# A change to a kernel

A Trainium2 kernel in raw Bass. Each change is traced through the code before it is run; then its result is given, and at the end why.

## The inputs

From the reference program:

~~~python
D_MODEL = 1024
BATCH = 1
SEQ = 512
DEPTH = 1
DEC_BATCH = 8
DEC_SEQ = 16
PAST_LEN = 1024
CHUNK = 64
CONV_W = 4
LRU_WIDTH = 1024
LRU_HEADS = 8
LRU_BLOCK = LRU_WIDTH // LRU_HEADS
LRU_C = 8.0
D_INNER = 2 * D_MODEL
SSD_HEAD_DIM = 64
SSD_HEADS = D_INNER // SSD_HEAD_DIM
SSD_GROUPS = 4
HEADS_PER_GROUP = SSD_HEADS // SSD_GROUPS
D_STATE = 128
SSD_CONV_DIM = D_INNER + 2 * SSD_GROUPS * D_STATE
N_BRANCH = 2
FFN_DIM = 2816
EPS = 1e-6
IN_COLS = 2 * LRU_WIDTH + D_INNER + SSD_CONV_DIM + SSD_HEADS + N_BRANCH * D_MODEL
kernel_name = 'hybrid_rglru_ssd_macaron_stream_step'
~~~

The reference program's inputs, by name, type and shape:

~~~text
x_prompt: float32 [1, 512, 1024]
x_sample: float32 [8, 16, 1024]
state_lru_conv: float32 [1, 8, 3, 1024]
state_lru_h: float32 [1, 8, 1024]
state_ssd_conv: float32 [1, 8, 3, 3072]
state_ssd_h: float32 [1, 8, 32, 64, 128]
norm_ffn1_g: float32 [1, 1024]
ffn1_w_up: float32 [1, 1024, 5632]
ffn1_w_down: float32 [1, 2816, 1024]
norm_mix_g: float32 [1, 1024]
w_in: float32 [1, 1024, 9248]
b_gate: float32 [1, 2048]
lru_conv_w: float32 [1, 4, 1024]
lru_conv_b: float32 [1, 1024]
lru_w_rg: float32 [1, 8, 128, 128]
lru_b_rg: float32 [1, 1024]
lru_w_ig: float32 [1, 8, 128, 128]
lru_b_ig: float32 [1, 1024]
lru_lambda: float32 [1, 1024]
ssd_conv_w: float32 [1, 4, 3072]
ssd_conv_b: float32 [1, 3072]
ssd_dt_bias: float32 [1, 32]
ssd_A_log: float32 [1, 32]
ssd_D: float32 [1, 32]
ssd_norm_g: float32 [1, 2048]
w_br_lru: float32 [1, 1024, 1024]
w_br_ssd: float32 [1, 2048, 1024]
w_out: float32 [1, 1024, 1024]
norm_ffn2_g: float32 [1, 1024]
ffn2_w_up: float32 [1, 1024, 5632]
ffn2_w_down: float32 [1, 2816, 1024]
norm_final_g: float32 [1024]
~~~

## The kernel

This version passes the check below. Parts that the changes do not touch are left out, as marked.

~~~python
from contextlib import ExitStack
import concourse.bass as bass
from concourse import mybir
F32 = mybir.dt.float32
F32R = mybir.dt.float32r
ACT = mybir.ActivationFunctionType
ALU = mybir.AluOpType
P = 128
D_MODEL = 1024
SEQ, DEC_B, DEC_L = 512, 8, 16
TOK = SEQ + DEC_B * DEC_L
HALF = TOK // 2
KT = D_MODEL // P
NT = TOK // P
FFN = 2816
FFN_GROUPS = [8, 8, 6]
HEADS, HD, NS = 32, 64, 128
GROUPS, HPG = 4, 8
PAIRS = HPG // 2
# ... lines 20 to 22 left out
HIST = 3
BLOCKS, BLOCK = TOK // DEC_L, HIST + DEC_L
LAST = SEQ // DEC_L - 1
TAIL = HIST * (1 + DEC_B)
# ... lines 27 to 36 stand in the diff
C_G1, C_S3, C_S2, C_UP1 = range(1, 5)
# ... lines 38 to 44 stand in the diff
U_DT, O_DT = U_FFN1 + FFN_UNITS, O_FFN1 + FFN_UNITS
U_GL, O_GL = U_DT + 1, O_DT + 1
U_LRU, O_LRU = U_GL + 1, O_GL + 1
U_GRP, O_GRP = U_LRU + 2 * KT, O_LRU + 2 * KT
FILL = {0: ([("z", 0, 0), ("bl", 0)],
# ... lines 50 to 62 left out
GATE_AFTER = 2
# ... lines 64 to 70 left out
        before, beside, behind, beside_last, middle, late = FILL[g]
# ... lines 72 to 86 left out
U_AT, O_AT = {("gl", 0): U_GL}, {("gl", 0): O_GL}
U_OUT, O_OUT = U_GRP, O_GRP
for name, units, outs in mixer_order():
    U_AT[name], O_AT[name] = U_OUT, O_OUT
    U_OUT, O_OUT = U_OUT + units, O_OUT + outs
U_FFN2, O_FFN2 = U_OUT + KT, O_OUT + KT
U_END, O_FIN = U_FFN2 + FFN_UNITS, O_FFN2 + FFN_UNITS
TAIL_OUTS = 2
STACK = 4
TAIL_DMAS = 4 * STACK + 2
# ... lines 97 to 101 left out
V_LCW, V_BR, V_BI, V_LAM, V_NF1, V_NMIX, V_NF2, V_SNG, V_BG = (128 + x for x in (0, 32, 40, 48, 56, 64, 72, 80, 96))
# ... lines 103 to 122 left out
SEMAPHORES = """const x_half xin0 xin1 xin2 xin3 xin4 params w_in0 w_in1 w_hi_done w_lo_done out_ready out_free
sq_clear sq_done sq_part sq_added sq_summed ln_ready rs_act rs_step xn_done xh_done xl_done raw_v ff_th ff_s ff_hi ff_lo start_v start_a g1_in w_part0 w_part1 w_part2 w_part_hi w_part_lo g1_mm g1_cp hist_mm vec_mm
# ... lines 125 to 131 stand in the diff
def stacked(rows, c):
    return rows.rearrange("r (j c n) -> c r j n", c=STACK, n=P)[c]
# ... lines 134 to 137 left out
def layer(nc, x_prompt, x_sample, state_lru_conv, state_lru_h, state_ssd_conv, state_ssd_h,
# ... lines 139 to 145 left out
    with ctx:
        def sb(stack, name, shape, dt=F32):
            return stack.enter_context(nc.sbuf_tensor(name, shape, dt))
# ... lines 149 to 154 left out
        resid = sb(ctx, "resid", [P, KT, TOK])
# ... lines 156 to 164 left out
        x_hi = sb(ctx, "x_hi", [P, KT, TOK], F32R)
        x_lo = sb(ctx, "x_lo", [P, KT, TOK], F32R)
        w_raw = sb(ctx, "w_raw", [P, 2, KT, P])
        w_hi = sb(ctx, "w_hi", [P, 2, KT, P], F32R)
# ... lines 169 to 186 left out
        squares = sb(ctx, "squares", [P, 2, TOK])
        rstd = sb(ctx, "rstd", [P, TOK])
# ... lines 189 to 191 left out
        rvar = sb(ctx, "rvar", [P, TOK])
        xss = sb(ctx, "xss", [P, NT])
# ... lines 194 to 199 stand in the diff
            with ExitStack() as late:
                x_res = sb(late, "x_res", [P, KT, TOK])
# ... lines 202 to 207 left out
            ff_h = sb(sc, "ff_h", [P, TOK])
# ... lines 209 to 213 left out
            with ExitStack() as seven:
                s_hi = sb(seven, "s_hi", [P, 3, KH, P], F32R)
                t_hi = sb(seven, "t_hi", [P, 4, KH, HALF], F32R)
                with ExitStack() as over:
                    t_raw = sb(over, "t_raw", [P, 4, KH, HALF])
                t_lo = sb(seven, "t_lo", [P, 4, KH, HALF], F32R)
# ... lines 220 to 257 left out
            after = sb(sc, "after", [P, HPG, P])
# ... lines 259 to 264 left out
        pu = [ctx.enter_context(nc.psum_tensor(f"pu{i}", [P, 2, 512], F32)) for i in range(2)]
# ... lines 266 to 275 left out
        def v(col, n=1):
            return vec[:, bass.ds(col, n)]
        fin_at = (pn[1], pu[O_FIN % 2], pn[0], pu[(O_FIN - 1) % 2], pn[1])
        fin_sums = pu[(O_FIN - 1) % 2][:, 0, HALF:HALF + NT]
        def out(o):
            return pu[o % 2][:, :, 0:HALF]
# ... lines 282 to 287 left out
        def ffn_plan(u, o, ci):
            for gi, n in enumerate(FFN_GROUPS):
                ups = UP_UNITS[gi]
# ... lines 291 to 307 stand in the diff
            return squares[:, i, 0:KH * P].rearrange("p (k c) -> p k c", k=KH)
        block = ctx.enter_context(nc.Block())
        @block.sync
        def _(sp):
            def load(k, base, per, i, src, nk=KT, wide=False):
                side = (base + k) % 2
                if not (isinstance(i, int) and base + per * i + k < 2):
                    sp.wait_ge(s["w_lo_done"], per * i + (base + k - 1))
                dst = w_raw[:, side, 0:nk, :]
                if wide:
                    dst = w_raw[:, side, :, :].rearrange("p (k two) c -> p k (two c)", two=2)
                sp.dma_start(dst, src).then_inc(s[f"w_in{side}"], 16)
            def cols(w, c, k0=0, nk=KT, width=P):
                return w[k0 * P:(k0 + nk) * P, bass.ds(c, width)].rearrange("(k p) c -> p k c", p=P)
# ... lines 322 to 347 stand in the diff
                    tile0 += n
            for t in range(NT):
                src = x_prompt[0, t * P:(t + 1) * P, :] if t < NT - 1 else x_sample.rearrange("b l d -> (b l) d")
                sp.dma_start(x_rows[:, t, :], src).then_inc(s[f"xin{t}"], 16)
# ... lines 352 to 407 left out
        def _(pool):
# ... lines 409 to 571 left out
            pool.dma_start(lru_h_s[0].rearrange("b (k n) -> (b k) n", n=P), htail_rows[KT:, :]).then_inc(s["tails_out"], 16)
            pool.wait_ge(s["tails_out"], 16 * TAIL_DMAS)
        @block.tensor
        def _(pe):
            def open_out(o):
                if not (isinstance(o, int) and o < 2):
                    pe.wait_ge(s["out_free"], o - 1)
            def products(dst, side, tiles, hi, lo, ready=None, amid=None):
                n, at, ins = 3 * len(tiles), 0, None
                for k, c in tiles:
                    for w, a in ((w_hi, hi), (w_lo, hi), (w_hi, lo)):
                        if ready and w is w_hi and k >= ready[3]:
                            pe.wait_ge(s[ready[0 if a is hi else 1]], ready[2] + (k + 1))
                        for h in range(2):
                            ins = pe.matmul(dst[:, h, :], w[:, side, c, :], a[:, k, h * HALF:(h + 1) * HALF],
                                            start=(at == 0), stop=(at == n - 1))
                        at += 1
                    if amid and k in amid:
                        amid[k]()
                ins.then_inc(s["out_ready"], 1)
            def unit(ub, ob, per_u, per_o, i, hi, lo, nk=KT, ready=None, amid=None):
                pe.wait_ge(s["w_lo_done"], i * per_u + (ub + 1))
                open_out(i * per_o + ob)
                products(out(ob), ub % 2, [(t, t) for t in range(nk)], hi, lo, ready, amid)
            def norm_sum(sq_end):
                pe.wait_ge(s["sq_added"], sq_end)
                for h in range(2):
                    ins = pe.matmul(pn[0][:, h, 0:HALF], ones[:, :], rvar[:, h * HALF:(h + 1) * HALF],
                                    start=True, stop=True)
                ins.then_inc(s["sq_summed"], 1)
# ... lines 602 to 624 stand in the diff
                        for k in range(2):
                            unit(ud + k, od + k, 2, 2, i, mid_hi, mid_lo, n, ready=hidden if k == 0 else None)
                    if last:
# ... lines 628 to 649 stand in the diff
                    return lambda k: buf[:, side, k0 + k, :]
                def xt(buf, k0, h):
# ... lines 652 to 658 left out
                pe.wait_ge(s["st_lo"], CUT_PER * m + CUT_W1)
                if i == 0:
# ... lines 661 to 681 stand in the diff
                    ins = pe.matmul(fin_sums[:, t:t + 1], rvar[:, t * P:(t + 1) * P], ones[:, 0:1], start=True, stop=True)
                ins.then_inc(s["fin_sum"], 1)
            def last_unit(u, o, hi, lo, nk):
                pe.wait_ge(s["w_lo_done"], u + 1)
# ... lines 686 to 697 left out
            def first_unit():
                open_out(O_FFN1)
                dst = out(O_FFN1)
# ... lines 701 to 960 left out
        def _(act):
            def cut_weights(u, per, i):
                side = u % 2
                act.wait_ge(s[f"w_in{side}"], i * (8 * per) + 16 * (u // 2 + 1))
                act.activation(w_hi[:, side, :, :], w_raw[:, side, :, :], ACT.Copy).then_inc(s["w_hi_done"], 1)
            def take(u, o, per_u, per_o, i):
                act.wait_ge(s["out_ready"], i * per_o + (o + 1))
                cut_weights(u + 2, per_u, i)
# ... lines 969 to 982 left out
            def norm_cut(k):
                act.wait_ge(s["xn_done"], XN_MIX + k + 1)
                act.activation(act_hi[:, k, :], squares[:, k % 2, :], ACT.Copy).then_inc(s["xh_done"], 1)
            def ffn(u, o, ci, n_norm, mid_hi, final):
# ... lines 987 to 1012 stand in the diff
                    def down(i, k, ahead=True):
                        if ahead:
# ... lines 1015 to 1017 left out
                        if gi == len(FFN_GROUPS) - 1:
# ... lines 1019 to 1022 left out
                                               scale=v(i * 2 + (V_NFIN + k))).then_inc(s["fin_g"], 1)
# ... lines 1024 to 1042 stand in the diff
                        cut_s2(m)
                        down(KT // 2 - 1, 0, False)
# ... lines 1045 to 1052 left out
                    if last:
# ... lines 1054 to 1059 left out
                        for h in range(2):
                            part = slice(h * HALF, (h + 1) * HALF)
# ... lines 1062 to 1069 left out
            def cut_s2(m):
                act.wait_ge(s["st_sum"], SUM_PER * m + SUM_S2)
                act.activation(s_hi[:, 2, :, :], more_sums(0), ACT.Copy).then_inc(s["st_hi"], 1)
            def cut_w1(m):
                act.wait_ge(s[f"st_in{m % 2}"], 64 * (m // 2 + 1))
                act.activation(w_hi[:, side(m), :, :].rearrange("p (s k) c -> p s k c", s=2), raw_blocks(m)[0], ACT.Copy).then_inc(s["st_hi"], 1)
            def cut_s31(m):
                act.wait_ge(s["st_sum"], SUM_PER * m + SUM_A)
                act.activation(s_hi[:, 0:2, :, :].rearrange("p s k c -> p s (k c)"), s_raw[:, :, 0:KH * P], ACT.Copy).then_inc(s["st_hi"], 1)
            def cut_s4(m):
                act.wait_ge(s["st_sum"], SUM_PER * m + SUM_S4)
# ... lines 1081 to 1098 stand in the diff
                    act.wait_ge(s["st_u"], U_PER * m)
                act.activation(ff_g[:, HALF:TOK], g2, ACT.Copy).then_inc(s["st_c"], 1)
                q(Q6)
                act.activation(ff_g[:, 0:HALF], x, ACT.Copy).then_inc(s["st_c"], 1)
# ... lines 1103 to 1116 left out
                act.wait_ge(s["ff_s"], 2 * tile)
# ... lines 1118 to 1121 left out
            def token_root(part):
                cols = (slice(0, 2), slice(2, NT))[part]
# ... lines 1124 to 1148 left out
            def lru_decay():
                lam = vec[:, V_LAM:V_LAM + KT]
                act.wait_ge(s["start_v"], 1)
                act.activation(lam_t[:, 0, :], lam, ACT.Abs).then_inc(s["start_a"], 1)
                act.wait_ge(s["start_a"], 1)
                act.activation(lam_t[:, 1, :], lam_t[:, 0, :], ACT.Exp, scale=-1.0).then_inc(s["start_a"], 1)
                act.wait_ge(s["start_v"], 2)
                act.activation(lam_t[:, 3, :], lam_t[:, 2, :], ACT.Ln).then_inc(s["start_a"], 1)
# ... lines 1157 to 1458 left out
        def _(dve):
            def stt(dst, a, scalar, b, op0, op1):
                return dve.scalar_tensor_tensor(out=dst, in0=a, scalar=scalar, in1=b, op0=op0, op1=op1)
            def cut_weights(u, per, i):
                side = u % 2
                dve.wait_ge(s["w_hi_done"], i * per + (u + 1))
                dve.tensor_tensor(w_lo[:, side, :, :], w_raw[:, side, :, :], w_hi[:, side, :, :].bitcast(F32),
                                  ALU.subtract).then_inc(s["w_lo_done"], 1)
            def take(u, o, per_u, per_o, i, ahead=True):
                if ahead:
                    cut_weights(u + 2, per_u, i)
                dve.wait_ge(s["out_ready"], i * per_o + (o + 1))
# ... lines 1471 to 1479 left out
                def step(j, ins):
                    ins.then_inc(s["rs_step"], 1)
                    dve.wait_ge(s["rs_step"], n * 4 + j)
# ... lines 1483 to 1501 left out
            def scale_raw(o):
                dve.wait_ge(s["out_ready"], o + 1)
                dve.tensor_tensor(out(o), out(o), halves(rstd[:, :]), ALU.mult).then_inc(s["raw_v"], 1)
            def ffn(u, o, ci, n_norm, mid_hi, mid_lo, final):
                norm_scale(n_norm, 1.0 / D_MODEL)
# ... lines 1507 to 1515 stand in the diff
                        dve.wait_ge(s["ff_th"], i + (cc + 1))
# ... lines 1517 to 1567 stand in the diff
                        r = halves(feature_tile(resid, i * 2 + k))
                        stt(r, out(od + k), 0.25, r, ALU.mult, ALU.add).then_inc(s["out_free"], 1)
                        if gi == len(FFN_GROUPS) - 1:
                            add_square(i * 2 + ((SQ_FIN if final else SQ_MIX) + k), k)
                            if not final:
# ... lines 1573 to 1604 stand in the diff
                        add_blocks(m)
# ... lines 1606 to 1610 left out
                    else:
# ... lines 1612 to 1618 stand in the diff
                            for k in range(2):
                                down(i, k)
                    if last:
                        down(KT // 2 - 1, 0, False)
                        for h in range(2):
                            part = slice(h * HALF, (h + 1) * HALF)
# ... lines 1625 to 1633 left out
                            dve.tensor_tensor(rvar[:, part], rvar[:, part], squares[:, 1, part], ALU.add).then_inc(s["fin_add"], 1)
                            token_var(h)
            def add_blocks(m):
# ... lines 1637 to 1644 stand in the diff
                chained("st_sum", base, dve.tensor_tensor(pair_sums, both, w2[:, 1:2].to_broadcast([P, 2, KH, P]), ALU.add), SUM_A)
                chained("st_sum", base, dve.tensor_tensor(more_sums(0), sums(1), w1[:, 0], ALU.add), SUM_S2)
                dve.tensor_tensor(more_sums(1), more_sums(0), w1[:, 1], ALU.add).then_inc(s["st_sum"], 1)
            def cut_done(m, step):
                dve.wait_ge(s["st_hi"], CUT_PER * m + step)
            def cut_s2(m):
                cut_done(m, CUT_S2)
                dve.tensor_tensor(s_lo[:, 2, :, :], more_sums(0), s_hi[:, 2, :, :].bitcast(F32), ALU.subtract).then_inc(s["st_lo"], 1)
            def cut_w1(m):
                cut_done(m, CUT_W1)
                dve.tensor_tensor(w_lo[:, side(m), :, :].rearrange("p (s k) c -> p s k c", s=2), raw_blocks(m)[0],
                                  w_hi[:, side(m), :, :].bitcast(F32).rearrange("p (s k) c -> p s k c", s=2), ALU.subtract).then_inc(s["st_lo"], 1)
            def cut_s31(m):
                cut_done(m, CUT_S31)
                dve.tensor_tensor(s_lo[:, 0:2, :, :].rearrange("p s k c -> p s (k c)"), s_raw[:, :, 0:KH * P],
                                  s_hi[:, 0:2, :, :].bitcast(F32).rearrange("p s k c -> p s (k c)"), ALU.subtract).then_inc(s["st_lo"], 1)
            def cut_s4(m):
                cut_done(m, CUT_S4)
                dve.tensor_tensor(w_lo[:, side(m, 1), KH:KT, :], more_sums(1), w_hi[:, side(m, 1), KH:KT, :].bitcast(F32), ALU.subtract).then_inc(s["st_lo"], 1)
            def cut_w22(m):
                cut_done(m, CUT_W22)
                dve.tensor_tensor(w_lo[:, side(m, 1), 0:KH, :], raw_blocks(m)[1][:, 0], w_hi[:, side(m, 1), 0:KH, :].bitcast(F32), ALU.subtract).then_inc(s["st_lo"], 1)
            def seven_gate(m, tile):
                dve.wait_ge(s["ff_th"], tile + 1)
                dve.wait_ge(s["ff_s"], 2 * tile)
                stt(halves(ff_a[:, :]), halves(ff_t[:, :]), 1.0, banks(m)[1][:, :, 0:HALF], ALU.add, ALU.mult).then_inc(s["ff_s"], 1)
            def seven_out(m, tile):
                seven_gate(m, tile)
                dve.wait_ge(s["st_q"], Q_PER * m + Q4)
                dve.wait_ge(s["ff_s"], 2 * tile + 1)
                dve.wait_ge(s["ff_lo"], tile)
                stt(halves(ff_h[:, :]), halves(ff_a[:, :]), -1.0, banks(m)[0][:, :, 0:HALF], ALU.mult, ALU.mult).then_inc(s["ff_s"], 1)
# ... lines 1677 to 1689 stand in the diff
                else:
# ... lines 1691 to 1695 left out
                dve.tensor_tensor(x, x, ff_g[:, HALF:TOK], ALU.add).then_inc(s["st_u"], 1)
                dve.wait_ge(s["st_q"], Q_PER * m + Q3)
                dve.tensor_tensor(g2, g2, ff_g[:, 0:HALF], ALU.add).then_inc(s["st_u"], 1)
                if not end:
                    cut_s31(m + 1)
            def token_var(part):
                cols = (slice(0, 2), slice(2, NT))[part]
# ... lines 1703 to 1711 left out
            def chained(name, base, ins, j):
                ins.then_inc(s[name], 1)
                dve.wait_ge(s[name], base + j)
# ... lines 1715 to 1729 left out
            def first_rows():
                dve.wait_ge(s["hist_mm"], 1)
                dve.tensor_copy(tail[:, :, HIST:TAIL].rearrange("p (b c) w -> p b c w", b=2),
                                pn[1][:, :, 0:384].rearrange("p b (c w) -> p b c w", c=16))
                for two in range(2):
                    half = slice(two * HD, (two + 1) * HD)
                    dve.tensor_copy(d_skip[half, :], d_row[half, two::2])
                dve.wait_ge(s["vec_mm"], 1)
                dve.tensor_copy(h0_lru[:, :, :].rearrange("p k b -> p b k"), pn[0][:, 1, 0:KT * DEC_B].rearrange("p (b k) -> p b k", b=DEC_B))
                chained("start_v", 0, dve.tensor_copy(vec[:, :], pn[0][:, 0, 0:V_END]), 1)
# ... lines 1740 to 2204 left out
~~~

## The check

Each version is built for the chip and then run in the instruction-level simulator with its race detector on. The run must end, and the outputs must be finite and agree with the reference within bounds. A version can fail by a data race, a semaphore race, a deadlock, NaN or inf, wrong values, a read of memory that it has not written, or a refusal by the build. The simulator fills memory that was never written with NaN and refuses most reads of bytes that still belong to an earlier tile.

## Change 1, to the kernel above

~~~diff
--- before.py
+++ after.py
@@ -27,10 +27,11 @@
 EPS = 1e-6
 TINY = 1e-30
 GELU_C, GELU_A = 0.7978845608028654, 0.044715
-PLAIN = [8, 0, 0]
+PLAIN = [4, 0, 0]
 UP_UNITS = [2 * n for n in PLAIN]
-RUNS = tuple((f, gi) for f in range(2) for gi in range(len(FFN_GROUPS)) if not PLAIN[gi])
-RUN_AT = {run: sum(FFN_GROUPS[gi] for _, gi in RUNS[:n]) for n, run in enumerate(RUNS)}
+RUNS = tuple((f, gi) for f in range(2) for gi in range(len(FFN_GROUPS)))
+RUN_AT = {run: sum(FFN_GROUPS[gi] - PLAIN[gi] for _, gi in RUNS[:n]) for n, run in enumerate(RUNS)}
+SECOND = RUN_AT[1, 0]
 KH = KT // 2
 Q_PER, C_PER, SUM_PER, CUT_PER, U_PER = 7, 4, 3, 5, 2
 Q1, Q5, Q6, Q2, Q7, Q3, Q4 = range(1, 8)
@@ -38,7 +39,7 @@
 SUM_A, SUM_S2, SUM_S4 = range(1, 4)
 CUT_S2, CUT_W1, CUT_S31, CUT_S4, CUT_W22 = range(1, 6)
 U_UP2, U_GATE2 = 1, 2
-TN_AT = 2
+TN_ORDER = (0, 2, 1, 3)
 FFN_UNITS = sum(UP_UNITS) + 8 * len(FFN_GROUPS)
 PRE_OUTS = NT
 U_FFN1, O_FFN1 = 0, PRE_OUTS
@@ -125,7 +126,7 @@
 hist_in ext_in conv tail_in wg_in gates_mm lru_v lru_a htail_in spill e_out es_in0 es_in1 yl_hi_done yl_lo_done
 dt_v dt_a dt_p after_v da_in0 da_in1 xb_th xb_out z_th ssd_p ssd_a ssd_v bseq
 h0_in0 h0_in1 hs_step old_mm old_cp c_split fs_mm fs_cp ns_mm ns_v hs_out0 hs_out1 hp_mm hp_cp hp_out yz yn_hi_done yn_lo_done br_s gl_th gl_mul gl_out0 gl_out1 gl_in gl_next gl_last gs_add gs_out
-tn_x tn_t tn_v tn_hi tn_lo bn_v bn_hi bn_lo st_in0 st_in1 st_sum st_hi st_lo st_q st_c st_u
+xf_v tn_v tn_hi tn_lo x_read bn_hi bn_lo st_in0 st_in1 st_sum st_hi st_lo st_q st_c st_u
 ma_in0 ma_in1 ma_in2 ma_in3 mg_b mg_v mh_done ml_done reload tail_mm tail_cp tails_out fin_half fin_r fin_sq fin_add fin_g fin_sum fin_a fin_v y_a y_v y_dma""".split()
 def feature_tile(buf, i):
     return buf[:, bass.ds(i, 1), :].rearrange("p o n -> p (o n)")
@@ -194,6 +195,8 @@
         g1 = sb(ctx, "g1", [P, KT])
         with ExitStack() as sc:
             x_rows = sb(sc, "x_rows", [P, NT, D_MODEL])
+        with ExitStack() as over:
+            x_full = sb(over, "x_full", [P, 2, KT, TOK])
         act_hi = sb(ctx, "act_hi", [P, KT, TOK], F32R)
         act_lo = sb(ctx, "act_lo", [P, KT, TOK], F32R)
         with ExitStack() as sc:
@@ -291,17 +294,21 @@
                 yield gi, n, u, o, ci, u + ups, o + ups
                 u, o, ci = u + ups + KT, o + ups + KT, ci + n
         def run_of(u, gi):
-            return RUN_AT.get((int(u != U_FFN1), gi))
+            return RUN_AT[int(u != U_FFN1), gi]
+        def normed(k):
+            return x_full[:, k // KH, KH + k % KH, :]
+        def normed_half(a, h):
+            return x_full[:, a, KH:KT, h * HALF:(h + 1) * HALF]
         def raw_blocks(m):
             w1, w2 = ((w_raw[:, a, :, :].rearrange("p (s k) c -> p s k c", s=2) for a in range(2)) if m % 2 == 0 else
                       (xq[:, a, 0:KH, HALF:HALF + 2 * P].rearrange("p k (s c) -> p s k c", s=2) for a in range(2)))
             both = w_raw[:, :, 0:KH, :] if m % 2 == 0 else xq[:, :, 0:KH, HALF:HALF + P]
             return w1, w2, both
         def banks(m):
-            o = O_FFN2 if m >= RUN_AT[1, 1] else O_FFN1
+            o = O_FFN2 if m >= SECOND else O_FFN1
             return (pu[o % 2], pu[(o + 1) % 2]) if m % 2 == 0 else (pn[0], pn[1])
         def side(m, other=0):
-            return ((U_FFN2 if m >= RUN_AT[1, 1] else U_FFN1) + other) % 2
+            return ((U_FFN2 if m >= SECOND else U_FFN1) + other) % 2
         def sums(i):
             return s_raw[:, i, 0:KH * P].rearrange("p (k c) -> p k c", k=KH)
         def more_sums(i):
@@ -322,26 +329,26 @@
             def load_ffn(u, o, ci, w_up, w_down, first):
                 tile0 = 0
                 for gi, n, uu, oo, _, ud, _ in ffn_plan(u, o, ci):
-                    run = run_of(u, gi)
-                    if run is None:
-                        with sp.Fori(1 if first and gi == 0 else 0, n) as i:
+                    run, plain = run_of(u, gi), PLAIN[gi]
+                    if plain:
+                        with sp.Fori(1 if first else 0, plain) as i:
                             for k in range(2):
                                 load(k, uu, 2, i, cols(w_up, i * P + (tile0 * P + k * FFN)))
-                        read = oo + 2 * n
-                    else:
-                        for i in range(n):
-                            m = run + i
-                            if i == 0:
-                                sp.wait_ge(s["w_lo_done"], uu)
-                            elif i == 1 and gi == 1:
-                                sp.wait_ge(s["out_ready"], read)
-                            else:
-                                sp.wait_ge(s["st_lo"], CUT_PER * (m - 2) + CUT_W22)
-                            w1, w2, _ = raw_blocks(m)
-                            gate, up = (tile0 + i) * P, FFN + (tile0 + i) * P
-                            for dst, c, k0 in ((w2[:, 1], up, 0), (w1[:, 0], gate, 0), (w2[:, 0], up, KH), (w1[:, 1], gate, KH)):
-                                sp.dma_start(dst, cols(w_up, c, k0, KH)).then_inc(s[f"st_in{m % 2}"], 16)
-                        sp.wait_ge(s["st_lo"], CUT_PER * (run + n - 2) + CUT_W22)
+                    for i in range(n - plain):
+                        m = run + i
+                        if i == 0:
+                            sp.wait_ge(s["w_lo_done"], ud - 1)
+                        elif i == 1 and plain:
+                            sp.wait_ge(s["out_ready"], oo + 2 * plain)
+                        else:
+                            sp.wait_ge(s["st_lo"], CUT_PER * (m - 2) + CUT_W22)
+                        w1, w2, _ = raw_blocks(m)
+                        gate, up = (tile0 + plain + i) * P, FFN + (tile0 + plain + i) * P
+                        for side_, at, c, k0 in ((w1, 0, gate, 0), (w1, 1, gate, KH), (w2, 1, up, 0), (w2, 0, up, KH)):
+                            if i == 0 and side_ is w2 and at == 1:
+                                sp.wait_ge(s["w_lo_done"], ud)
+                            sp.dma_start(side_[:, at], cols(w_up, c, k0, KH)).then_inc(s[f"st_in{m % 2}"], 16)
+                    sp.wait_ge(s["st_lo"], CUT_PER * (run + n - plain - 2) + CUT_W22)
                     with sp.Fori(0, KT // 2) as i:
                         for k in range(2):
                             load(k, ud, 2, i, cols(w_down, i * (2 * P) + k * P, tile0, n), n)
@@ -602,23 +609,21 @@
             def ffn(u, o, ci, x_hi, x_lo, mid_hi, mid_lo, xh0, between, after):
                 cut = ("xh_done", "xl_done", xh0, 0)
                 for gi, n, uu, ou, cc, ud, od in ffn_plan(u, o, ci):
-                    run = run_of(u, gi)
-                    if run is not None:
-                        if gi == 1:
-                            fill_flags(int(u != U_FFN1))
-                        for i in range(n):
-                            pair(run + i, cc + i, i, ou)
-                        pe.wait_ge(s["ff_s"], 2 * (cc + n - 1))
-                    if gi == 0:
+                    run, plain = run_of(u, gi), PLAIN[gi]
+                    if plain:
                         if u == U_FFN1:
                             first_unit()
                         else:
                             unit(uu, ou, 2, 2, 0, x_hi, x_lo, ready=cut, amid={5: between})
                         unit(uu + 1, ou + 1, 2, 2, 0, x_hi, x_lo)
-                        with pe.Fori(1, n) as i:
-                            for k in range(2):
-                                unit(uu + k, ou + k, 2, 2, i, x_hi, x_lo)
-                        after()
+                        for i in range(1, plain):
+                            if i == plain - 1:
+                                after()
+                            unit(uu, ou, 2, 2, i, x_hi, x_lo)
+                            unit(uu + 1, ou + 1, 2, 2, i, x_hi, x_lo, amid={KH - 1: half_read} if i == plain - 1 else None)
+                    for i in range(n - plain):
+                        pair(run + i, cc + plain + i, i, od, int(u != U_FFN1), plain)
+                    pe.wait_ge(s["ff_s"], 2 * (cc + n - 1))
                     hidden = ("ff_hi", "ff_lo", cc, n - 2)
                     last = u == U_FFN2 and gi == len(FFN_GROUPS) - 1
                     with pe.Fori(0, KT // 2 - (1 if last else 0)) as i:
@@ -628,22 +633,22 @@
                         unit(ud + KT - 2, od + KT - 2, 0, 0, 0, mid_hi, mid_lo, n)
                         last_unit(ud + KT - 1, od + KT - 1, mid_hi, mid_lo, n)
             def fill_flags(f):
-                pe.wait_ge(s["tn_lo"], KH * (f + 1))
-                pe.wait_ge(s["bn_lo"], KH * (f + 1))
                 if f == 0:
                     pe.wait_ge(s["start_v"], 1)
                 else:
                     pe.wait_ge(s["tail_cp"], TAIL_OUTS)
                     pe.wait_ge(s["rs_step"], 4 * (GROUPS + 2) + 4)
                 for bank in (pn[1][:, 0, 0:HALF], pn[0][:, 0, 0:HALF]):
-                    pe.matmul(bank, w_hi[:, side(RUN_AT[f, 1], 1), 0, :], x_hi[:, KH, 0:HALF], start=True, stop=True)
+                    pe.matmul(bank, w_hi[:, side(RUN_AT[f, 0], 1), 0, :], x_hi[:, 0, 0:HALF], start=True, stop=True)
+            def half_read():
+                pe.sem_inc(s["x_read"], 1)
             def seventh(dst, hi, lo, b_hi, b_lo, start, stop):
                 for k in range(KH):
                     for w, a in ((hi, b_hi), (lo, b_hi), (hi, b_lo)):
                         ins = pe.matmul(dst, w(k), a(k), start=start and k == 0 and w is hi and a is b_hi,
                                         stop=stop and k == KH - 1 and a is b_lo, skip_group_check=True)
                 ins.then_inc(s["st_q"], 1)
-            def pair(m, tile, i, ob):
+            def pair(m, tile, i, ob, f, plain):
                 two, one = banks(m)
                 up1, x, g1_, g2 = two[:, 0, 0:HALF], two[:, 1, 0:HALF], one[:, 0, 0:HALF], one[:, 1, 0:HALF]
                 def wt(buf, side, k0):
@@ -661,21 +666,31 @@
                     pe.wait_ge(s["out_free"], ob - 1)
                 elif i > 1:
                     pe.wait_ge(s["ff_s"], 2 * (tile - 1))
+                if plain and i == 0:
+                    pe.wait_ge(s["bn_lo"], 3 * f + 1)
                 q(x, ("w", side(m), 0), ("x", 0, 0), start=True, stop=True)
                 pe.wait_ge(s["st_lo"], CUT_PER * m + CUT_S31)
                 if i == 0:
                     pe.wait_ge(s["out_free"], ob)
+                if plain and i == 0:
+                    pe.wait_ge(s["tn_lo"], 4 * f + 4)
                 q(g2, ("s", 1, 0), ("t", 0), start=True, stop=True)
                 pe.wait_ge(s["st_c"], C_PER * m + C_G1)
                 q(x, ("s", 2, 0), ("t", 1), stop=True)
+                if plain and i == 0:
+                    pe.wait_ge(s["bn_lo"], 3 * f + 2)
                 q(g1_, ("w", side(m), KH), ("x", KH, 0), stop=True)
                 pe.wait_ge(s["st_c"], C_PER * m + C_S2)
                 q(x, ("s", 0, 0), ("t", 2), stop=True)
                 pe.wait_ge(s["st_lo"], CUT_PER * m + CUT_S4)
+                if plain and i == 0:
+                    pe.wait_ge(s["bn_lo"], 3 * f + 3)
                 q(g2, ("w", side(m, 1), KH), ("x", KH, 1), stop=True)
                 pe.wait_ge(s["st_lo"], CUT_PER * m + CUT_W22)
                 pe.wait_ge(s["st_c"], C_PER * m + C_UP1)
                 q(up1, ("w", side(m, 1), 0), ("t", 3), stop=True)
+                if plain and i == 0:
+                    fill_flags(f)
             def token_sums(part):
                 pe.wait_ge(s["fin_add"], part + 1)
                 for t in ((0, 1), (2, 3, 4))[part]:
@@ -987,26 +1002,47 @@
                 norm_rstd(n_norm, 1.0 / D_MODEL)
                 f = int(final)
                 for gi, n, uu, ou, cc, ud, od in ffn_plan(u, o, ci):
-                    run = run_of(u, gi)
-                    def up_pair(i):
-                        take(uu, ou, 2, 2, i)
+                    run, plain = run_of(u, gi), PLAIN[gi]
+                    def up_gate(i, ahead=True):
+                        if ahead:
+                            take(uu, ou, 2, 2, i)
                         act.wait_ge(s["out_free"], i * 2 + (ou + 1))
                         act.activation(ff_t[:, :], ff_g[:, :], ACT.Tanh, scale=0.5).then_inc(s["ff_th"], 1)
-                        take(uu + 1, ou + 1, 2, 2, i)
+                    def up_hidden(i):
                         act.wait_ge(s["out_free"], i * 2 + (ou + 2))
                         act.activation(feature_tile(mid_hi, i), ff_h[:, :], ACT.Copy).then_inc(s["ff_hi"], 1)
-                    if run is None:
-                        for i in range(n):
-                            up_pair(i)
-                            if TN_AT <= i < TN_AT + KH:
-                                k = i - TN_AT
-                                act.wait_ge(s["tn_v"], KH * f + k + 1)
-                                act.activation(t_hi[:, :, k, :], t_raw[:, :, k, :], ACT.Copy).then_inc(s["tn_hi"], 1)
-                    else:
-                        for i in range(n):
-                            seven_pair(run + i, cc + i, i, mid_hi, i == n - 1, ud, ou)
-                        act.wait_ge(s["ff_s"], 2 * (cc + n))
-                        act.activation(mid_hi[:, n - 1, :], ff_h[:, :], ACT.Copy).then_inc(s["ff_hi"], 1)
+                    def up_pair(i):
+                        up_gate(i)
+                        take(uu + 1, ou + 1, 2, 2, i)
+                        up_hidden(i)
+                    def cut_half_sums(*which):
+                        for j in which:
+                            act.wait_ge(s["tn_v"], 4 * f + TN_ORDER.index(j) + 1)
+                            act.activation(t_hi[:, j, :, :], t_raw[:, j, :, :], ACT.Copy).then_inc(s["tn_hi"], 1)
+                    def cut_half(a, h):
+                        act.activation(x_hi[:, KH * a:KH * (a + 1), h * HALF:(h + 1) * HALF], normed_half(a, h),
+                                       ACT.Copy).then_inc(s["bn_hi"], 1)
+                    if plain:
+                        up_pair(0)
+                        up_pair(1)
+                        cut_half_sums(*TN_ORDER[:2])
+                        up_pair(2)
+                        cut_half_sums(*TN_ORDER[2:])
+                        cut_s2(run)
+                        act.wait_ge(s["out_ready"], ou + 7)
+                        cut_w1(run)
+                        up_gate(3, False)
+                        act.wait_ge(s["x_read"], f + 1)
+                        cut_half(0, 0)
+                        cut_s31(run)
+                        act.wait_ge(s["out_ready"], ou + 8)
+                        cut_s4(run)
+                        cut_half(1, 0)
+                    for i in range(n - plain):
+                        before = [lambda: up_hidden(3), lambda: cut_half(1, 1)] if plain and i == 0 else []
+                        seven_pair(run + i, cc + plain + i, plain + i, mid_hi, i == n - plain - 1, ud, od if i == 0 else None, before)
+                    act.wait_ge(s["ff_s"], 2 * (cc + n))
+                    act.activation(mid_hi[:, n - 1, :], ff_h[:, :], ACT.Copy).then_inc(s["ff_hi"], 1)
                     last = final and gi == len(FFN_GROUPS) - 1
                     if last:
                         act.wait_ge(s["tails_out"], 16 * TAIL_DMAS)
@@ -1024,19 +1060,10 @@
                             else:
                                 act.activation(feature_tile(x_hi, i * 2 + k), feature_tile(resid, i * 2 + k), ACT.Copy,
                                                scale=v(i * 2 + (V_NMIX + k))).then_inc(s["xh_done"], 1)
-                    def half_tiles(k):
-                        act.wait_ge(s["bn_v"], 2 * (KH * f + k) + 1)
-                        act.activation(x_hi[:, k, 0:HALF], squares[:, 0, 0:HALF], ACT.Copy).then_inc(s["bn_hi"], 1)
-                        act.wait_ge(s["bn_v"], 2 * (KH * f + k) + 2)
-                        act.activation(x_hi[:, KH + k, :], squares[:, 1, :], ACT.Copy).then_inc(s["bn_hi"], 1)
-                    if gi == 0:
-                        for j in range(KH):
-                            half_tiles(j)
-                            down(j // 2, j % 2)
-                            if j == 1 and not final:
-                                lru_decay()
+                    if gi == 0 and not final:
+                        lru_decay()
                     if gi < len(FFN_GROUPS) - 1:
-                        with act.Fori(KH // 2 if gi == 0 else 0, KT // 2 - 1) as i:
+                        with act.Fori(0, KT // 2 - 1) as i:
                             for k in range(2):
                                 down(i, k)
                         m = run_of(u, gi + 1)
@@ -1081,18 +1108,20 @@
                 act.activation(w_hi[:, side(m, 1), KH:KT, :], more_sums(1), ACT.Copy).then_inc(s["st_hi"], 1)
             def cut_w22(m):
                 act.activation(w_hi[:, side(m, 1), 0:KH, :], raw_blocks(m)[1][:, 0], ACT.Copy).then_inc(s["st_hi"], 1)
-            def seven_pair(m, tile, i, mid_hi, end, ud, ob):
+            def seven_pair(m, tile, j, mid_hi, end, ud, ob, before):
                 two, one = banks(m)
                 up1, x, g1_, g2 = two[:, 0, 0:HALF], two[:, 1, 0:HALF], one[:, 0, 0:HALF], one[:, 1, 0:HALF]
                 def q(step):
                     act.wait_ge(s["st_q"], Q_PER * m + step)
                 q(Q1)
-                if i == 0:
+                if ob is not None:
                     act.wait_ge(s["out_free"], ob)
                 act.activation(g1_, x, ACT.Copy).then_inc(s["st_c"], 1)
-                if i:
+                for step in before:
+                    step()
+                if ob is None:
                     act.wait_ge(s["ff_s"], 2 * tile)
-                    act.activation(mid_hi[:, i - 1, :], ff_h[:, :], ACT.Copy).then_inc(s["ff_hi"], 1)
+                    act.activation(mid_hi[:, j - 1, :], ff_h[:, :], ACT.Copy).then_inc(s["ff_hi"], 1)
                 cut_w22(m)
                 q(Q5)
                 if m:
@@ -1507,9 +1536,9 @@
                 dve.wait_ge(s["rs_step"], n_norm * 4 + 4)
                 f = int(final)
                 for gi, n, uu, ou, cc, ud, od in ffn_plan(u, o, ci):
-                    run = run_of(u, gi)
-                    def up_pair(i, first=False, amid=None):
-                        take(uu, ou, 2, 2, i, not first)
+                    run, plain = run_of(u, gi), PLAIN[gi]
+                    def up_gate(i, first=False, ahead=True):
+                        take(uu, ou, 2, 2, i, ahead and not first)
                         dve.tensor_tensor(halves(ff_g[:, :]), halves(rstd[:, :]), out(ou), ALU.mult).then_inc(s["out_free"], 1)
                         if first:
                             cut_weights(uu + 2, 2, i)
@@ -1517,51 +1546,80 @@
                         stt(ff_a[:, :], ff_t[:, :], 1.0, ff_g[:, :], ALU.add, ALU.mult).then_inc(s["ff_s"], 1)
                         dve.wait_ge(s["ff_s"], i * 2 + (2 * cc + 1))
                         dve.tensor_tensor(ff_a[:, :], ff_a[:, :], rstd[:, :], ALU.mult).then_inc(s["ff_s"], 1)
-                        if amid:
-                            amid()
-                        take(uu + 1, ou + 1, 2, 2, i)
+                    def up_hidden(i, ahead=True):
+                        take(uu + 1, ou + 1, 2, 2, i, ahead)
                         dve.wait_ge(s["ff_s"], i * 2 + (2 * cc + 2))
                         dve.tensor_tensor(halves(ff_h[:, :]), halves(ff_a[:, :]), out(ou + 1), ALU.mult).then_inc(s["out_free"], 1)
+                    def up_lo(i):
                         dve.wait_ge(s["ff_hi"], i + (cc + 1))
                         dve.tensor_tensor(feature_tile(mid_lo, i), ff_h[:, :], feature_tile(mid_hi, i).bitcast(F32),
                                           ALU.subtract).then_inc(s["ff_lo"], 1)
-                    def gain(k):
-                        return v(V_NF2 + k) if final else g1[:, k:k + 1]
-                    def normed(k):
-                        for j in range(2):
-                            ins = stt(squares[:, j, :], resid[:, k + KH * j, :], gain(k + KH * j), rstd[:, :], ALU.mult, ALU.mult)
-                        chained("tn_x", KH * f, ins, k + 1)
-                    def token_sums_raw(k):
-                        if k:
-                            dve.wait_ge(s["tn_v"], KH * f + k)
-                        normed(k)
-                        t1, t2, t3, t4 = (t_raw[:, j, k, :] for j in range(4))
-                        b11, b12 = squares[:, 0, 0:HALF], squares[:, 0, HALF:TOK]
-                        b21, b22 = squares[:, 1, 0:HALF], squares[:, 1, HALF:TOK]
-                        dve.tensor_tensor(t1, b11, b12, ALU.subtract)
-                        base = 2 * (KH * f + k)
-                        chained("tn_t", base, dve.tensor_tensor(t3, b22, b12, ALU.subtract), 1)
-                        chained("tn_t", base, stt(t2, t3, -1.0, b11, ALU.mult, ALU.subtract), 2)
-                        stt(t4, t2, -1.0, b21, ALU.mult, ALU.subtract).then_inc(s["tn_v"], 1)
-                    def token_sums_lo(k):
-                        dve.wait_ge(s["tn_hi"], KH * f + k + 1)
-                        dve.tensor_tensor(t_lo[:, :, k, :], t_raw[:, :, k, :], t_hi[:, :, k, :].bitcast(F32),
-                                          ALU.subtract).then_inc(s["tn_lo"], 1)
-                    if run is None:
-                        for i in range(n):
-                            lo_of = i - TN_AT - 1
-                            up_pair(i, i == 0, (lambda: token_sums_lo(lo_of)) if 0 <= lo_of < KH else None)
-                            if TN_AT <= i < TN_AT + KH:
-                                if i == TN_AT and final:
-                                    dve.wait_ge(s["tails_out"], 16 * TAIL_DMAS)
-                                    dve.wait_ge(s["hp_out"], 16 * GROUPS)
-                                token_sums_raw(i - TN_AT)
-                    else:
-                        for i in range(n):
-                            seven_pair(run + i, cc + i, i, mid_hi, mid_lo, i == n - 1, ud)
-                        seven_out(run + n - 1, cc + n - 1)
-                        cut_weights(ud + 1, 0, 0)
-                        seven_lo(cc + n - 1, mid_hi, mid_lo, n - 1)
+                    def normalise(k0, k1):
+                        for k in range(k0, k1):
+                            gain = v(V_NF2 + k) if final else g1[:, k:k + 1]
+                            stt(normed(k), resid[:, k, :], gain, rstd[:, :], ALU.mult, ALU.mult).then_inc(s["xf_v"], 1)
+                    def half_sums(*which):
+                        for j in which:
+                            at = TN_ORDER.index(j)
+                            if at == 0:
+                                dve.wait_ge(s["xf_v"], KT * (f + 1))
+                            if at > 1:
+                                dve.wait_ge(s["tn_v"], 4 * f + at)
+                            dst = t_raw[:, j, :, :]
+                            if j == 0:
+                                ins = dve.tensor_tensor(dst, normed_half(0, 0), normed_half(0, 1), ALU.subtract)
+                            elif j == 2:
+                                ins = dve.tensor_tensor(dst, normed_half(1, 1), normed_half(0, 1), ALU.subtract)
+                            elif j == 1:
+                                ins = stt(dst, t_raw[:, 2, :, :], -1.0, normed_half(0, 0), ALU.mult, ALU.subtract)
+                            else:
+                                ins = stt(dst, t_raw[:, 1, :, :], -1.0, normed_half(1, 0), ALU.mult, ALU.subtract)
+                            ins.then_inc(s["tn_v"], 1)
+                    def half_sums_lo(*which):
+                        for j in which:
+                            dve.wait_ge(s["tn_hi"], 4 * f + TN_ORDER.index(j) + 1)
+                            dve.tensor_tensor(t_lo[:, j, :, :], t_raw[:, j, :, :], t_hi[:, j, :, :].bitcast(F32),
+                                              ALU.subtract).then_inc(s["tn_lo"], 1)
+                    def half_lo(a, h):
+                        part = slice(h * HALF, (h + 1) * HALF)
+                        dve.wait_ge(s["bn_hi"], 3 * f + a + h + 1)
+                        dve.tensor_tensor(x_lo[:, KH * a:KH * (a + 1), part], normed_half(a, h),
+                                          x_hi[:, KH * a:KH * (a + 1), part].bitcast(F32), ALU.subtract).then_inc(s["bn_lo"], 1)
+                    if plain:
+                        up_gate(0, True)
+                        normalise(0, KH)
+                        up_hidden(0)
+                        up_lo(0)
+                        normalise(KH, KT)
+                        if final:
+                            dve.wait_ge(s["tails_out"], 16 * TAIL_DMAS)
+                            dve.wait_ge(s["hp_out"], 16 * GROUPS)
+                        up_gate(1)
+                        half_sums(*TN_ORDER[:2])
+                        up_hidden(1)
+                        up_lo(1)
+                        half_sums(*TN_ORDER[2:])
+                        up_gate(2)
+                        half_sums_lo(*TN_ORDER[:2])
+                        up_hidden(2)
+                        up_lo(2)
+                        half_sums_lo(*TN_ORDER[2:])
+                        if not final:
+                            first_rows()
+                        add_blocks(run)
+                        cut_s2(run)
+                        up_gate(3, ahead=False)
+                        cut_w1(run)
+                        half_lo(0, 0)
+                        cut_s31(run)
+                        up_hidden(3, False)
+                        before = lambda: (half_lo(1, 0), up_lo(3), half_lo(1, 1))
+                    for i in range(n - plain):
+                        seven_pair(run + i, cc + plain + i, plain + i, mid_hi, mid_lo, i == n - plain - 1, ud, i == 0,
+                                   before if plain and i == 0 else None)
+                    seven_out(run + n - plain - 1, cc + n - 1)
+                    cut_weights(ud + 1, 0, 0)
+                    seven_lo(cc + n - 1, mid_hi, mid_lo, n - 1)
                     last = final and gi == len(FFN_GROUPS) - 1
                     def down(i, k, ahead=True):
                         take(ud + k, od + k, 2, 2, i, ahead)
@@ -1573,32 +1631,10 @@
                                 dve.wait_ge(s["xh_done"], i * 2 + (XH_RAW + k + 1))
                                 stt(feature_tile(x_lo, i * 2 + k), feature_tile(resid, i * 2 + k), v(i * 2 + (V_NMIX + k)),
                                     feature_tile(x_hi, i * 2 + k).bitcast(F32), ALU.mult, ALU.subtract).then_inc(s["xl_done"], 1)
-                    def half_tiles(k):
-                        if k == 0:
-                            dve.wait_ge(s["out_ready"], od)
-                            dve.wait_ge(s["tn_v"], KH * f + KH)
-                        else:
-                            dve.wait_ge(s["bn_lo"], KH * f + k)
-                        part = slice(0, HALF)
-                        stt(squares[:, 0, part], resid[:, k, part], gain(k), rstd[:, part], ALU.mult, ALU.mult).then_inc(s["bn_v"], 1)
-                        stt(squares[:, 1, :], resid[:, k + KH, :], gain(k + KH), rstd[:, :], ALU.mult, ALU.mult).then_inc(s["bn_v"], 1)
-                    def half_tiles_lo(k):
-                        part = slice(0, HALF)
-                        dve.wait_ge(s["bn_hi"], 2 * (KH * f + k) + 1)
-                        dve.tensor_tensor(x_lo[:, k, part], squares[:, 0, part], x_hi[:, k, part].bitcast(F32), ALU.subtract)
-                        dve.wait_ge(s["bn_hi"], 2 * (KH * f + k) + 2)
-                        dve.tensor_tensor(x_lo[:, k + KH, :], squares[:, 1, :], x_hi[:, k + KH, :].bitcast(F32),
-                                          ALU.subtract).then_inc(s["bn_lo"], 1)
-                    if gi == 0:
-                        for j in range(KH):
-                            half_tiles(j)
-                            half_tiles_lo(j)
-                            down(j // 2, j % 2)
-                            if j == 1 and not final:
-                                first_rows()
-                                lru_decay()
+                    if gi == 0 and not final:
+                        lru_decay()
                     if gi < len(FFN_GROUPS) - 1:
-                        with dve.Fori(KH // 2 if gi == 0 else 0, KT // 2 - 1) as i:
+                        with dve.Fori(0, KT // 2 - 1) as i:
                             for k in range(2):
                                 down(i, k)
                         m = run_of(u, gi + 1)
@@ -1612,7 +1648,7 @@
                         clear_sum(GROUPS + 2 if final else 0)
                         if not final:
                             dve.wait_ge(s["const"], N_CONST)
-                            dve.wait_ge(s["st_q"], Q_PER * (run + n))
+                            dve.wait_ge(s["st_q"], Q_PER * (run + n - plain))
                             dve.tensor_tensor(after[:, :, :], le_mask[:, 0:1, :].to_broadcast([P, HPG, P]),
                                               ident[:, :].unsqueeze(1).to_broadcast([P, HPG, P]), ALU.subtract).then_inc(s["after_v"], 1)
                         with dve.Fori(0, KT // 2 - (1 if last else 0)) as i:
@@ -1637,8 +1673,6 @@
                 w1, w2, both = raw_blocks(m)
                 base = SUM_PER * m
                 dve.wait_ge(s[f"st_in{m % 2}"], 64 * (m // 2 + 1))
-                if m in RUN_AT.values():
-                    dve.wait_ge(s["bn_lo"], KH * (1 + (m >= RUN_AT[1, 1])))
                 if m:
                     dve.wait_ge(s["st_lo"], CUT_PER * (m - 1) + CUT_S4)
                 pair_sums = s_raw[:, :, 0:KH * P].rearrange("p s (k c) -> p s k c", k=KH)
@@ -1677,13 +1711,15 @@
             def seven_lo(tile, mid_hi, mid_lo, j):
                 dve.wait_ge(s["ff_hi"], tile + 1)
                 dve.tensor_tensor(mid_lo[:, j, :], ff_h[:, :], mid_hi[:, j, :].bitcast(F32), ALU.subtract).then_inc(s["ff_lo"], 1)
-            def seven_pair(m, tile, i, mid_hi, mid_lo, end, ud):
+            def seven_pair(m, tile, j, mid_hi, mid_lo, end, ud, begin, before):
                 two, one = banks(m)
-                if i:
+                if not begin:
                     seven_out(m - 1, tile - 1)
                 cut_s4(m)
-                if i:
-                    seven_lo(tile - 1, mid_hi, mid_lo, i - 1)
+                if before:
+                    before()
+                if not begin:
+                    seven_lo(tile - 1, mid_hi, mid_lo, j - 1)
                 cut_w22(m)
                 if end:
                     cut_weights(ud, 0, 0)
~~~

### Trace

1. Inventory, in diff order.
- Constants: `PLAIN=[4,0,0]`, and every group now has a run. `SECOND`, `TN_ORDER`.
- Semaphores: `xf_v`, `x_read` replace `tn_x`, `tn_t`, `bn_v`.
- SBUF: `x_full [P,2,KT,TOK]` over `act_hi`/`act_lo`. Helpers `normed`, `normed_half`.
- `banks`, `side`: threshold `SECOND`.
- SP: the run's raw loads into `w_raw`/`xq` start on `ud - 1`, then `ud`.
- PE: unrolled plain units, `half_read` on `x_read`, `fill_flags` moved, `tn_lo`/`bn_lo` waits in `pair`.
- ACT: `cut_half_sums`, `cut_half`, early cuts of the first run pair.
- DVE: `normalise`, `half_sums`, `half_lo`; `first_rows` moved; `half_tiles` and the `bn_lo` wait in `add_blocks` removed.

2. Counts. Group 0 has 4 plain tiles (8 units) and 4 seventh-product pairs. `RUN_AT` values are 0, 4, 12, 18, 22, 30, so `SECOND` = 18. `FFN_UNITS` = 8 + 24 = 32. Every run has even length and starts on an even m.

3. `x_full` space. `act_hi` and `act_lo` are each 8*640*4 = 20480 B and follow the same base, so `x_full` (40960 B) ends where they end, given sequential placement. `x_rows` is 5*1024*4 = 20480 B, also there; its rows have reached `resid` before `rstd` exists. `normed(k)` uses tiles 4..7 of each half, while plain tiles write mid tiles 0..3 (taking mid as the act pair; the ffn call is left out). The first write to mid tile 4 is in pair j=5, on ACT after `ff_s >= 2*tile`, which DVE reaches after `half_lo(1, 1)`. No overlap there.

4. Half sums. Old: t1=b11-b12, t3=b22-b12, t2=-t3-b11, t4=-t2-b21. The new j=0,2,1,3 give the same four. j=0 waits `xf_v >= 8(f+1)`; j=1 waits `tn_v >= 4f+2`; j=3 waits `4f+3`. `t_lo` lies over `t_raw`; `half_sums_lo(0,2)` comes after j=1 and j=3 have read their raw sources. PE waits `tn_lo >= 4f+4` before the first t operand. Closed.

5. Can ACT and DVE block each other? DVE `up_gate(2)` needs `w_hi_done` for unit 6, which ACT gives after `cut_half_sums(0,2)`, needing `tn_v` 2, already sent. `half_sums_lo(1,3)` needs ACT after `up_hidden(2)`; its `out_free` was sent. In pair 0, ACT `before` runs after Q1; PE Q1 needs `st_lo` CUT_W1 and `bn_lo` 3f+1, both issued by DVE before its own pair. DVE `up_lo(3)` needs `ff_hi` from ACT's `up_hidden(3)`, which needs Q1 and `out_free`. No cycle. `st_hi` order s2, w1, s31, s4, w22 matches CUT 1..5.

6. `fill_flags` after pair 0. It writes the banks `pn[1]` and `pn[0]`, used first by odd m=1 or 19. Its weight tile is covered by pair 0's CUT_W22 wait and `x_hi[:,0,0:HALF]` by `bn_lo` 1. `start_v >= 1` follows `first_rows`' reads. ACT's next `cut_w22` waits Q1 of the next pair, which PE issues later. Closed.

7. `xq` at i=1. SP waits `out_ready >= oo + 8`, unit 7 complete, so the second halves of x tiles 0..3 appear free (`xq`'s declaration is left out).

8. `half_read`. `pe.sem_inc(s["x_read"], 1)` stands alone after the k=3 products of unit 7. ACT then waits `x_read >= f+1` and overwrites `x_hi[:, 0:4, 0:HALF]`; DVE follows on `x_lo`. Are the k=0..3 matmuls complete when it fires? The Trainium skill's PSUM page states that a semaphore increment on a sequencer instruction waits only for dispatch, not completion, and that an increment must ride on the producing instruction or on a drain. ACT's preceding wait, `out_ready >= ou+7`, covers only unit 6. If `sem_inc` is such an instruction, the last of 24 matmuls can still be reading `x_hi`/`x_lo`. Nothing else orders that read with `cut_half(0, 0)`; the later `ou+8` wait follows the write. The body of `sem_inc` is not printed, so this stays a strong suspicion.

9. SP loads for FFN1. ud = 8. `w_lo_done >= 7` says units 0..6 are cut. Unit 6 lies in `w_raw` side 0, and m=0 gives `w1 = w_raw[:,0]`: free. `w2` (side 1, unit 7) waits for 8. Correct for even `U_FFN1`.

10. The same lines for FFN2, m=18, again even: `w1 = w_raw[:,0]` whatever the parity of `U_FFN2`. Plain units sit at `(base + k) % 2`. If `U_FFN2` is odd, unit U+6 is in side 1 and unit U+7 in side 0. `w_lo_done >= ud - 1` = U+7 then covers U..U+6 only, and the DMA `side_[:, at]` for w1 writes side 0 while unit U+7 waits to be cut (DVE cuts it one unit later, in `take` of unit U+5). The removed line waited for every plain unit before any load.

11. Parity of `U_FFN2`. `U_DT` = 32, `U_GL` = 33, `U_LRU` = 34, `U_GRP` = 50; the rest is in `mixer_order`, left out. By columns: 2048+2048+3072+2048 are 16+16+24+16 = 72 full tiles, and the 32 dt columns make one more unit, 73. Output projections in whole sets of eight or four add an even number, as does the final `KT`. That suggests 32 + 73 + even, odd. `side(m)` taking `U_FFN2 % 2` fits a parity that is not assumed. The sum is an estimate, not printed.

12. Remaining places. `after()` now runs before unit 6, so `hist_mm`/`vec_mm` come before DVE's `first_rows`; its body is left out. `lru_decay` on ACT and DVE both follow the pairs and precede the downs. The three-trip down loops now start at 0 with the last two outputs separate, so the counts hold. The `bn_lo` wait removed from `add_blocks` is replaced for `xq` by `out_ready`.

13. Weighing. The arithmetic, PSUM flags and cross waits hold. Two places leave an access unordered: the standalone `x_read` increment against matmul reads, met first in FFN1, and the FFN2 `w_raw[:,0]` load under `ud - 1` if the unit count is odd, as estimated. Both would show as two accesses nothing orders. The forecast is a data race, with doubt from the unseen `sem_inc` semantics and `mixer_order`.

Verdict before the run: it fails with a data race (chance of passing: 40 in 100).

### Result

The version failed with a data race.

~~~text
RaceCondition: Single-core race (core 0)
WRITE(x_hi) without proper synchronization with prior op READ(x_hi) which is PE instruction #393, but this WRITE is only synchronized with PE instructions through #390.
Prior Instruction I-1624 :  PE Matmult out=[dt.float32@pu0_set:[[1024, 128], [1, 320]]] in=[dt.float32r@x_hi_set:[[5120, 128], [1, 320]], dt.float32r@w_lo_set+1024:[[2048, 128], [1, 128]]] start_tensor_calc=False stop_tensor_calc=False tile_size=(128, 128) tile_position=(0, 0) 
Current Instruction I-11972 : ACT Activation wait:S[x_read]>=1 out=[dt.float32r@x_hi_set:[[5120, 128], [640, 4], [1, 320]]] in=[dt.float32@x_full_set+2560:[[10240, 128], [640, 4], [1, 320]], 0, 1, 0] func=ActivationFunctionType.Copy  update:S[bn_hi]++1
~~~

## Trying a fix

Step 8 found it. The matmul #393 reads `x_hi` into `pu0`, unit 7's output in FFN1, while `cut_half(0, 0)` writes after `x_read` >= 1 and is ordered only through #390. The increment must ride on the last k=3 matmul. Step 10's parity slip at `ud - 1` is mended too.

~~~diff
--- before.py
+++ after.py
@@ -338,5 +338,5 @@
                         m = run + i
                         if i == 0:
-                            sp.wait_ge(s["w_lo_done"], ud - 1)
+                            sp.wait_ge(s["w_lo_done"], ud - 1 + ud % 2)
                         elif i == 1 and plain:
                             sp.wait_ge(s["out_ready"], oo + 2 * plain)
@@ -595,5 +595,8 @@
                         at += 1
                     if amid and k in amid:
-                        amid[k]()
+                        if amid[k] is half_read:
+                            half_read(ins)
+                        else:
+                            amid[k]()
                 ins.then_inc(s["out_ready"], 1)
             def unit(ub, ob, per_u, per_o, i, hi, lo, nk=KT, ready=None, amid=None):
@@ -641,6 +644,6 @@
                 for bank in (pn[1][:, 0, 0:HALF], pn[0][:, 0, 0:HALF]):
                     pe.matmul(bank, w_hi[:, side(RUN_AT[f, 0], 1), 0, :], x_hi[:, 0, 0:HALF], start=True, stop=True)
-            def half_read():
-                pe.sem_inc(s["x_read"], 1)
+            def half_read(ins):
+                ins.then_inc(s["x_read"], 1)
             def seventh(dst, hi, lo, b_hi, b_lo, start, stop):
                 for k in range(KH):
~~~

The k=3 matmul completes after the earlier reads of tiles 0 to 3, and it is not the one that carries `out_ready`, so each carries one increment and `x_read` still counts one per FFN. With odd `ud` the load now waits for the last cut into side 0; that cut does not depend on the load, so no cycle arises. Left-out aliases, such as `xq` and the users of `pn` around `after()`, may still hide a fault. Chance of passing: 77 in 100.

The patched version passed the check.

The run confirms the cure for the `x_hi` race: the increment now completes with the last k=3 matmul, before the rest of unit 7 (not run on a chip). No run tested the `ud` hunk alone, and an odd `U_FFN2` rests on left-out lines, so "parity slip" is likely, not shown. For odd `ud` the `w2` load, side 1, could safely start at `ud - 1`; change 1 and the patch both hold it until `ud`.

## Why change 1 failed

The deciding rule is on the Trainium skill's PSUM page: a semaphore operation on the sequencer waits for dispatch and not for completion, so by itself it is no completion signal; the increment can ride on the producing instruction, on a later matmul, or on a drain. Before the change, `dve.wait_ge(s["out_ready"], od)` in `half_tiles` held these overwrites until the whole plain group was done.

A chip would be exposed too: ACT could overwrite operands still being streamed (not run).

The trace in hindsight. The forecast of a data race was right. Step 8 decided it, and the message settles its doubt about `sem_inc`.

Step 8, "the last of 24 matmuls can still be reading `x_hi`/`x_lo`": the 24th reads `x_lo` in `HALF:TOK`, which `cut_half(0, 0)` and `half_lo(0, 0)` leave alone. Exposed are the `h=0` reads.

Step 12, "replaced for `xq` by `out_ready`": an `out_ready` wait was already there at i=1 of group 1. The removed `bn_lo` wait ordered the first sums of a run after `half_tiles`' use of `squares`, of which `more_sums` returns slices. The change removes `half_tiles`, and with it that use.

Steps 3, 7, 11 and 12 lean on left-out lines. The second fault (steps 10 and 11) was not shown by a run. Step 11's count makes an odd `U_FFN2` likely. In the patched version `ud - 1 + ud % 2` holds the load of side 0 until its last cut whatever the parity, so the fault is closed there if it existed.

To carry over. When a change signals "operand read" partway through a matmul group so another engine may overwrite it, check that the increment is attached to a matmul at or after the last such read, or to a drain after it, and not to a sequencer instruction, which waits only for dispatch, with no drain or wait covering that read before it.
